# A change to a kernel

A Trainium2 kernel in raw Bass. Each change is traced through the code before it is run; then its result is given, and at the end why.

## The inputs

From the reference program:

~~~python
D_MODEL = 1024
BATCH = 1
SEQ = 512
DEPTH = 2
N_MIXERS = 2
N_SUBLAYERS = 3
ATTN_HEADS = 8
ATTN_HEAD_DIM = D_MODEL // (2 * ATTN_HEADS)
ATTN_V_DIM = 2 * ATTN_HEAD_DIM
Q_BLOCK = 128
NUM_BUCKETS = 32
MAX_DISTANCE = 128
HGRN_EXPAND = 128
HGRN_HEADS = D_MODEL // HGRN_EXPAND
HGRN_FORGET_DIM = HGRN_HEADS * HGRN_EXPAND
HGRN_HEAD_V = D_MODEL // HGRN_HEADS
HGRN_CHUNK = 64
D_FF = 2816
N_ATTN_LAYERS = (DEPTH + 1) // 2
N_HGRN_LAYERS = DEPTH // 2
EPS = 1e-6
DEPTH_2 = 1
GLA_HEADS = 4
GLA_DK = 48
GLA_DV = 96
GLA_GATE_RANK = 16
GLA_GATE_NORM = 16.0
GLA_CHUNK = 64
DSA_HEADS = 6
DSA_DH = 64
IDX_HEADS = 4
IDX_DIM = 32
TOPK_MAX = 256
QUERY_BLOCK = 128
POOL_GROUPS = 4
POOL_GC = 64
POOL_WINDOWS = (2, 4, 8, 16)
REL_BUCKETS = 32
REL_MAX_DIST = 128
GLA_W = GLA_HEADS * GLA_DV
DSA_W = DSA_HEADS * DSA_DH
POOL_W = POOL_GROUPS * POOL_GC
D_MIX = GLA_W + DSA_W + POOL_W
IN_COLS = sum(IN_SIZES)
_drawn_inputs = setup_inputs
def setup_inputs(seed=0):
    out = dict(first_inputs(seed))
    for name, value in second_inputs(seed + 1).items():
        if name != "x":
            out[name + "_2"] = value
    return out
def setup_inputs(seed=0):
    import zlib
    import numpy as np
    out = dict(_drawn_inputs(seed))
    spreads = {}
    factors = {'norm_g': 4.046,
     'attn_q_gain': 8.0,
     'attn_k_gain': 8.0,
     'attn_subln_gain': 8.0,
     'hgrn_out_gain': 25.08,
     'gla_gate_b_2': 18.137,
     'gla_norm_g_2': 22.685,
     'rel_bias_2': 64.0,
     'pool_scale_2': 18.654,
     'norm_g_2': 3.616,
     'gla_gate_w2_2': 3.954}
    for name, (base, spread) in spreads.items():
        noise = np.random.default_rng([zlib.crc32(name.encode()), seed]).standard_normal(out[name].shape)
        drawn = base * np.exp(spread * noise) if base else spread * noise
        out[name] = jnp.asarray(drawn.astype(out[name].dtype))
    for name, factor in factors.items():
        out[name] = (out[name] * factor).astype(out[name].dtype)
    return out
~~~

## The kernel

This version passes the check below. Parts that the changes do not touch are left out, as marked.

~~~python
from contextlib import ExitStack
import concourse.bass as bass
from concourse import mybir
P = 128
T = 512
D = 1024
KD = D // P
TT = T // P
FF = 2816
KF = FF // P
KH = KF // 2
SLOT = KH * P
EPS = 1e-6
HEADS = 8
HD = 64
LEVELS = 7
GH, GK, GV = 4, 48, 96
DH = 6
IH = 4
TOPK = 128
LAMBDA_INIT = 0.2
NEG = -1.0e30
LOW = -3.0e38
ALU = mybir.AluOpType
ACT = mybir.ActivationFunctionType
F32 = mybir.dt.float32
F32R = mybir.dt.float32r
AX_X = mybir.AxisListType.X
SIZES = (("gq", 192), ("gk", 192), ("gv", 384), ("gz", 16), ("ggate", 384), ("dq", 384), ("dk", 384),
# ... lines 30 to 51 left out
SECOND = second_blocks()
NATURAL = ("gv", "dv")
UP, DOWN = 2 * KF, 2 * KD
FIRST = {}
# ... lines 56 to 60 left out
BLOCKS = _at
def tiles_of(n):
    for f in ("F0", "F1", "F2", "F3"):
        if FIRST[f] + UP <= n < FIRST[f] + UP + DOWN:
            return KH
    return 9 if n >= FIRST["OUT"] else KD
class Line:
    def __init__(self, eng, own):
        self.eng, self.own, self.count, self.last, self.i, self.per = eng, own, {}, None, None, {}
    def __call__(self, ins, sem=None):
        sem = sem or self.own
        ins.then_inc(sem, 1)
        self.count[sem.name] = self.count.get(sem.name, 0) + 1
        self.last = sem
        return ins
    def value(self, sem):
        n = self.count.get(sem.name, 0)
        per = self.per.get(sem.name, 0)
        return self.i * per + n if self.i is not None and per else n
    def settle(self):
        if self.last is not None:
            self.eng.wait_ge(self.last, self.value(self.last))
# ... lines 83 to 96 left out
def program(nc, x, c, ada_w, ada_b, norm_g, ffn_w_in, ffn_w_down, attn_w_qkv, attn_w_o, attn_q_gain,
# ... lines 98 to 101 left out
    with ctx:
        def sb(name, shape, dt=F32, where=ctx):
            return where.enter_context(nc.sbuf_tensor(name, shape, dt))
        def sem(name):
            return ctx.enter_context(nc.semaphore(name))
# ... lines 107 to 112 left out
        ada = sb("ada", [P, 4, D])
        ada_sum = sb("ada_sum", [P, D])
        ident = sb("ident", [P, P])
        ones = sb("ones", [P, P])
# ... lines 117 to 120 left out
        cact = sb("cact", [P, KD])
# ... lines 122 to 124 left out
        sumsq = sb("sumsq", [P, T])
# ... lines 126 to 128 left out
        tmp = sb("tmp", [P, 4, T])
# ... lines 130 to 161 left out
        masks = sb("masks", [P, 8, P], F32, ph)
        hE, hqE, hkE, hP = (ada[:, i, :].rearrange("p (a n) -> p a n", n=T) for i in range(4))
        heG, hqG = tmp[:, 2, :], tmp[:, 3, :]
        hkd = sb("hkd", [P, T], F32, ph)
        hkn = sb("hkn", [P, T], F32, ph)
        hst = (rows[:, 0, :], rows[:, 1, :], hkn[:, 3 * P:4 * P])
        ho = ada_sum[:, 0:T]
        zero = ada_sum[:, T:2 * T]
        reset = ada_sum[:, 0:T]
        ph.close()
        ph = ExitStack()
# ... lines 173 to 181 left out
        s2 = sb("s2", [P, 3, 1, T], F32, ph)
        spare = ada[:, :, :].rearrange("p a (b n) -> p (a b) n", n=T)
        work, at2 = spare[:, 0:6, :], spare[:, 6:8, :]
        o2 = ada_sum[:, :].rearrange("p (a n) -> p a n", n=T)
        gE = s2[:, :, 0, :]
        poolw = sb("poolw", [P, 2, P], F32, ph)
# ... lines 188 to 194 left out
        B = [ctx.enter_context(nc.psum_tensor(f"bank{i}", [P, T], F32)) for i in range(8)]
        bias_dram = nc.dram_tensor("bias_scratch", (2, 8, P, 640), F32)
# ... lines 197 to 201 left out
        used = sem("used")
        ada_used = sem("ada_used")
        ada_done = sem("ada_done")
        setup = sem("setup")
        setup2 = sem("setup2")
# ... lines 207 to 212 left out
        sum_ready = sem("sum_ready")
        rms_ps = sem("rms_ps")
        rstd_ready = sem("rstd_ready")
        t_ready = sem("t_ready")
        hhi_ready = sem("hhi_ready")
# ... lines 218 to 295 left out
        def norm_col(i, j):
            return cols[:, 0, 8 * i + j:8 * i + j + 1]
        C_C, C_HG, C_LB, C_SUB, C_PS, C_QG, C_KG, C_GB, C_GN, C_AB = 64, 72, 80, 88, 89, 91, 92, 93, 95, 96
        L_EPS, L_ONE, L_NLAM, L_ZERO = 0, 1, 2, 3
# ... lines 300 to 313 left out
        def plus(i, per, base):
            return base if i is None else i * per + base
        HORDER = [("q", j) for j in range(8)] + [("v", j) for j in range(8)] + \
                 [("g", j) for j in range(8)] + [("f", j) for j in range(8)]
        HCOL = {"q": 0, "f": 1, "v": 2, "g": 3}
        FFN = (("F0", 0, 0, 3, 6), ("F1", 0, 1, 9, 9), ("F2", 1, 0, 0, 0), ("F3", 1, 1, 0, 0))
        def landings(n):
            total = 0
            for m in range(n % 4, n + 1, 4):
                if m >= FIRST["OUT"]:
                    total += 2
                elif m >= FIRST["P2"]:
                    total += len(SECOND[m - FIRST["P2"]][2])
                else:
                    total += 1
            return 16 * total
        def tmp_out(t):
            return tmp[:, 2 * (t % 2):2 * (t % 2) + 2, :]
        def load_ada(pool, q, kk, l, col, i=None):
            if q or kk >= 4:
                pool.wait_ge(ada_used, plus(i, 8, 8 * q + kk - 3))
            pool.dma_start(ada[:, kk % 4, :], ada_v[l, kk, :, col])\
                .then_inc((ada_landed if q < 3 else ada_landed_sw)[kk % 4], 16)
        def ada_loads(pool, q0, parts):
            with pool.Fori(0, parts) as i:
                for kk in range(8):
                    load_ada(pool, q0, kk, q0 // 9, bass.ds(plus(i, D, (q0 % 9) * D), D), i)
        def hgrn_pool(pool, line):
            g = nc.gpsimd
# ... lines 343 to 366 left out
        def level_at(n):
            return n // LEVELS * (LEVELS + 1) + n % LEVELS + 1
        def pv_h(h):
            return HEADS * TT + h
        def bias_tiles(act, dst, m, heads):
            src = bass.AP(tensor=bias_dram, offset=m * 8 * P * 640 + P - 1, ap=[[639, P], [P * 640, heads], [1, T]])
            act.dma_start(dst, src).then_inc(toep_in, 16)
        def split_hi(act, line, n, i=None):
            if n >= BLOCKS:
                return
            k = tiles_of(n)
            base = landings(n)
            act.wait_ge(landed[n % 4], plus(i, 16, base))
            if n >= 2:
                act.wait_ge(used, plus(i, 4, n - 1))
            if k == 9:
                line(nc.scalar.activation(w_hi[0:GV, n % 2, 0:GH * P], raw[0:GV, n % 4, 0:GH * P], ACT.Copy))
                line(nc.scalar.activation(w_hi[:, n % 2, GH * P:9 * P], raw[:, n % 4, GH * P:9 * P], ACT.Copy), hi_ready)
            else:
                line(nc.scalar.activation(w_hi[:, n % 2, 0:k * P], raw[:, n % 4, 0:k * P], ACT.Copy), hi_ready)
        def split_lo(dve, line, n, i=None):
            if n >= BLOCKS:
                return
            k = tiles_of(n)
            dve.wait_ge(hi_ready, plus(i, 4, n + 1))
            if k == 9:
                line(nc.vector.tensor_tensor(w_lo[0:GV, n % 2, 0:GH * P], raw[0:GV, n % 4, 0:GH * P],
                                             w_hi[0:GV, n % 2, 0:GH * P].bitcast(F32), ALU.subtract))
                line(nc.vector.tensor_tensor(w_lo[:, n % 2, GH * P:9 * P], raw[:, n % 4, GH * P:9 * P],
                                             w_hi[:, n % 2, GH * P:9 * P].bitcast(F32), ALU.subtract), lo_ready)
            else:
                line(nc.vector.tensor_tensor(w_lo[:, n % 2, 0:k * P], raw[:, n % 4, 0:k * P],
                                             w_hi[:, n % 2, 0:k * P].bitcast(F32), ALU.subtract), lo_ready)
        def residual_dve(dve, line, n, j, i=None):
            jj = plus(i, 2, j)
            dve.wait_ge(used, plus(i, 4, n + 1))
            bank = B[j % 2]
            xj = xT[:, bass.ds(jj, 1), :].rearrange("p a n -> p (a n)") if i is not None else xT[:, j, :]
            gc = gate_col[:, bass.ds(jj, 1)] if i is not None else gate_col[:, j:j + 1]
            line(nc.vector.scalar_tensor_tensor(out=xj, in0=bank[:, :], scalar=gc, in1=xj,
                                                op0=ALU.mult, op1=ALU.add), x_ready)
            dve.wait_ge(sq_ready, line.value(x_ready))
            line(nc.vector.tensor_tensor(sumsq[:, :], sumsq[:, :], sq[:, :], ALU.add), sum_ready)
        def residual_act(act, line, count, j, i=None):
            jj = plus(i, 2, j)
            act.wait_ge(x_ready, plus(i, 2, count))
            xj = xT[:, bass.ds(jj, 1), :].rearrange("p a n -> p (a n)") if i is not None else xT[:, j, :]
            line(nc.scalar.activation(sq[:, :], xj, ACT.Square), sq_ready)
        def product(pe, n, out_ap, xs, i=None, waits=None, rows_of=None):
# ... lines 416 to 428 left out
        H_TILES = [(h_hi[:, k, :], h_lo[:, k, :]) for k in range(KD)]
# ... lines 430 to 455 left out
        def norm_pe(pe, m):
            pe.wait_ge(sum_ready, KD * (m + 1))
            nc.tensor.matmul(B[5][:, :], ones[:, :], sumsq[:, :], start=True, stop=True).then_inc(rms_ps, 1)
        def norm_act(act, line, m, after):
            nc.scalar.preload_act_table_set("natural_log_exp_and_others")
            act.wait_ge(rms_ps, m + 1)
            line(nc.scalar.activation(lnt[:, :], B[5][:, :], ACT.Ln, bias=eps_c, scale=1.0 / D))
            line.settle()
            line(nc.scalar.activation(rstd[:, :], lnt[:, :], ACT.Exp, scale=-0.5), rstd_ready)
            if after:
                nc.scalar.preload_act_table(after)
            if m == 7:
                return
            for j in range(KD):
                act.wait_ge(t_ready, KD * m + j + 1)
                shift = mod[:, 24 * m + j:24 * m + j + 1] if m < 6 else small[:, 7:8]
                line(nc.scalar.activation(h_hi[:, j, :], tmp[:, j % 4, :], ACT.Identity, bias=shift), hhi_ready)
        def norm_dve(dve, line, m):
            if m < 6:
                line(nc.vector.tensor_scalar(scale_col[:, :], mod[:, 24 * m + 8:24 * m + 16], 1.0, None, ALU.add))
                line(nc.vector.tensor_scalar(gate_col[:, :], mod[:, 24 * m + 16:24 * m + 24],
                                             1.0 if m % 3 == 1 else 0.5, None, ALU.mult))
                line.settle()
                line(nc.vector.tensor_tensor(scale_col[:, :], scale_col[:, :], cols[:, 0, 8 * m:8 * m + 8], ALU.mult))
            else:
                line(nc.vector.tensor_copy(scale_col[:, :], cols[:, 0, 8 * m:8 * m + 8]))
                line(nc.vector.memset(gate_col[:, :], 1.0))
            dve.wait_ge(rstd_ready, m + 1)
            line(nc.vector.memset(sumsq[:, :], 0.0))
            line.settle()
            if m == 7:
                return
            def lower(j):
                dve.wait_ge(hhi_ready, KD * m + j + 1)
                shift = mod[:, 24 * m + j:24 * m + j + 1] if m < 6 else small[:, 7:8]
                line(nc.vector.scalar_tensor_tensor(out=h_lo[:, j, :], in0=tmp[:, j % 4, :], scalar=shift,
                                                    in1=h_hi[:, j, :].bitcast(F32), op0=ALU.add,
                                                    op1=ALU.subtract), h_ready)
            for j in range(KD):
                if j >= 4:
                    dve.wait_ge(h_ready, KD * m + j - 3)
                line(nc.vector.scalar_tensor_tensor(out=tmp[:, j % 4, :], in0=xT[:, j, :],
                                                    scalar=scale_col[:, j:j + 1], in1=rstd[:, :],
                                                    op0=ALU.mult, op1=ALU.mult), t_ready)
                if j:
                    lower(j - 1)
            lower(KD - 1)
        NORM_OF = {"F0": 0, "QKV": 1, "F1": 2, "F2": 3, "HIN": 4, "F3": 5, "P2": 6}
        RES_OF = {"F0": 1, "WO": 2, "F1": 3, "F2": 4, "HO": 5, "F3": 6, "OUT": 7}
        def ffn_pe(pe, name, fidx, q0, parts):
            n0 = FIRST[name]
            hb = KD * NORM_OF[name]
            def up(n, i, m, with_ada):
                for s in range(2):
                    pe.wait_ge(g_ready, plus(i, 2, 1 + KF * fidx + 2 * m + s))
                    for b in range(2):
                        product(pe, n + 2 * s + b, B[2 * s + b][:, :], H_TILES, i,
                                (h_ready, hb + 1) if s == b == 0 else None)
                if with_ada:
                    ada_pe(pe, q0 + m, i)
            if parts:
                with pe.Fori(0, parts) as i:
                    up(n0, i, 0, True)
            with pe.Fori(0, KF // 2 - parts) as i:
                up(n0 + 4 * parts, i, parts, False)
            pe.wait_ge(g_ready, 2 + KF * (fidx + 1))
            xb = KD * RES_OF[name]
            with pe.Fori(0, KD // 2) as i:
                for s in range(2):
                    pe.wait_ge(x_ready, plus(i, 2, xb + s - 1))
                    bank = B[s][:, :]
                    for b in range(2):
                        n = n0 + UP + 2 * s + b
                        pe.wait_ge(lo_ready, plus(i, 4, n + 1))
                        for k in range(KH):
                            f = b * KH + k
                            wh, wl = w_hi[:, n % 2, k * P:(k + 1) * P], w_lo[:, n % 2, k * P:(k + 1) * P]
                            nc.tensor.matmul(bank, wh, g_hi[:, f, :], start=(f == 0), stop=False)
                            nc.tensor.matmul(bank, wh, g_lo[:, f, :], start=False, stop=False)
                            last = nc.tensor.matmul(bank, wl, g_hi[:, f, :], start=False, stop=(f == KF - 1))
                        last.then_inc(used, 1)
        def ada_pe(pe, q, i=None):
            pe.wait_ge(ada_used, plus(i, 8, 8 * q + 8))
            for j in range(KD):
                col = B[4][:, bass.ds(plus(i, 8, 8 * q + j), 1)] if i is not None else B[4][:, 8 * q + j:8 * q + j + 1]
                last = nc.tensor.matmul(col, ada_sum[:, j * P:(j + 1) * P], ones[:, 0:1], start=True, stop=True)
            last.then_inc(ada_done, 1)
        def ada_dve(dve, line, q, kk, i=None):
            if q < 3:
                dve.wait_ge(ada_landed[kk % 4], 16 * (2 * q + kk // 4 + 1))
            else:
                dve.wait_ge(ada_landed_sw[kk % 4], plus(i, 32, 16 * (2 * (q - 3) + kk // 4 + 1)))
            if kk == 0:
                if q or i is not None:
                    dve.wait_ge(ada_done, plus(i, 1, q))
                line(nc.vector.tensor_scalar(ada_sum[:, :], ada[:, 0, :], cact[:, 0:1], None, ALU.mult), ada_used)
            else:
                dve.wait_ge(ada_used, plus(i, 8, 8 * q + kk))
                line(nc.vector.scalar_tensor_tensor(out=ada_sum[:, :], in0=ada[:, kk % 4, :],
                                                    scalar=cact[:, kk:kk + 1], in1=ada_sum[:, :],
                                                    op0=ALU.mult, op1=ALU.add), ada_used)
        def ada_take(dve, line, q0, parts):
            dve.wait_ge(ada_done, q0 + parts)
            a, b = 8 * q0, 8 * (q0 + parts)
            m = min(b, P)
            if a < m:
                line(nc.vector.tensor_tensor(mod[:, a:m], B[4][:, a:m], cols[:, 1, a:m], ALU.add))
            if b > P:
                line(nc.vector.tensor_tensor(mod[:, P:b], B[4][:, P:b], cols[:, 0, C_AB:C_AB + b - P], ALU.add))
            line.settle()
        def ffn_act(act, line, name, fidx, parts):
            n0 = FIRST[name]
            def up(n, i, m):
                for s in range(2):
                    split_hi(act, line, n + 2 * s + 1, i)
                    split_hi(act, line, n + 2 * s + 2, i)
                    f0 = KF * fidx + 2 * m + s
                    act.wait_ge(used, plus(i, 4, n + 2 * s + 2))
                    if f0:
                        act.wait_ge(gt_ready, plus(i, 2, f0))
                    line(nc.scalar.activation(sq[:, :], B[2 * s][:, :], ACT.Silu), silu_ready)
                    act.wait_ge(gt_ready, plus(i, 2, f0 + 1))
                    fi = g_hi[:, bass.ds(plus(i, 2, 2 * m + s), 1), :].rearrange("p a n -> p (a n)")
                    line(nc.scalar.activation(fi, tmp[:, s, :], ACT.Copy), ghi_ready)
            if n0 == 0:
                up(n0, None, 0)
            k = 1 if n0 == 0 else 0
            line.loop(k, KF // 2 - 1, lambda i: up(n0 + 4 * k, i, k), ((hi_ready, 4), (silu_ready, 2), (ghi_ready, 2)))
            up(n0 + 4 * (KF // 2 - 1), None, KF // 2 - 1)
            xb = KD * RES_OF[name]
            def down(n, i, m):
                for s in range(2):
                    split_hi(act, line, n + 2 * s + 1, i)
                    split_hi(act, line, n + 2 * s + 2, i)
                    residual_act(act, line, xb + 2 * m + s + 1, 2 * m + s, i)
            line.loop(0, KD // 2 - 1, lambda i: down(n0 + UP, i, 0), ((hi_ready, 4), (sq_ready, 2)))
            down(n0 + UP + 4 * (KD // 2 - 1), None, KD // 2 - 1)
        def ffn_dve(dve, line, name, fidx, q0, parts):
            n0 = FIRST[name]
            def up(n, i, m, with_ada):
                for s in range(2):
                    split_lo(dve, line, n + 2 * s + 1, i)
                    if with_ada:
                        for kk in ((0, 1, 2), (5, 6, 7))[s]:
                            ada_dve(dve, line, q0 + m, kk, i)
                    split_lo(dve, line, n + 2 * s + 2, i)
                    f0 = KF * fidx + 2 * m + s
                    dve.wait_ge(silu_ready, plus(i, 2, f0 + 1))
                    dve.wait_ge(g_ready, plus(i, 2, f0 + 2))
                    line(nc.vector.tensor_tensor(tmp[:, s, :], sq[:, :], B[2 * s + 1][:, :], ALU.mult), gt_ready)
                    if with_ada:
                        for kk in ((3, 4), ())[s]:
                            ada_dve(dve, line, q0 + m, kk, i)
                    dve.wait_ge(ghi_ready, plus(i, 2, f0 + 1))
                    f = bass.ds(plus(i, 2, 2 * m + s), 1)
                    line(nc.vector.tensor_tensor(g_lo[:, f, :].rearrange("p a n -> p (a n)"), tmp[:, s, :],
                                                 g_hi[:, f, :].rearrange("p a n -> p (a n)").bitcast(F32),
                                                 ALU.subtract), g_ready)
            per = ((lo_ready, 4), (gt_ready, 2), (g_ready, 2))
            line.loop(0, parts, lambda i: up(n0, i, 0, True), per + ((ada_used, 8),))
            line.loop(parts, KF // 2 - 1, lambda i: up(n0 + 4 * parts, i, parts, False), per)
            up(n0 + 4 * (KF // 2 - 1), None, KF // 2 - 1, False)
            if parts:
                ada_take(dve, line, q0, parts)
            def down(n, i, m):
                for s in range(2):
                    split_lo(dve, line, n + 2 * s + 1, i)
                    split_lo(dve, line, n + 2 * s + 2, i)
                    residual_dve(dve, line, n + 2 * s + 1, 2 * m + s, i)
            line.loop(0, KD // 2 - 1, lambda i: down(n0 + UP, i, 0), ((lo_ready, 4), (x_ready, 2), (sum_ready, 2)))
            down(n0 + UP + 4 * (KD // 2 - 1), None, KD // 2 - 1)
        def back_pe(pe, name, ybase, tiles, rows_of=None, pair=None):
            xb = KD * RES_OF[name]
            for j in range(KD):
                if j >= 2:
                    pe.wait_ge(x_ready, xb + j - 1)
                if j == 0:
                    pe.wait_ge(y_ready, ybase)
                xs = [tuple(half[0:(rows_of[k] if rows_of else P)] for half in (pair or y_pair)(k)) for k in range(tiles)]
                product(pe, FIRST[name] + j, B[j % 2][:, :], xs, rows_of=rows_of)
        def back_act(act, line, name):
            for j in range(KD):
                split_hi(act, line, FIRST[name] + j + 1)
                residual_act(act, line, KD * RES_OF[name] + j + 1, j)
        def back_dve(dve, line, name):
            for j in range(KD):
                split_lo(dve, line, FIRST[name] + j + 1)
                residual_dve(dve, line, FIRST[name] + j, j)
        def score_bank(u, comps, cc):
            return B[3 + (cc if comps == 2 else u % 2)]
        def rows_pe(pe, base, heads, comps, q_of, k_of, v_of, o_rows, ready, extra):
            n = heads * TT
            at = at1 if comps == 2 else at2
            def step(u):
                if u < n:
# ... lines 651 to 657 left out
                    for cc in range(comps):
                        last = nc.tensor.matmul(score_bank(u, comps, cc)[:, 0:w], q_of(h, cc)[:, i * P:(i + 1) * P],
                                                k_of(h, cc)[:, 0:w], start=True, stop=True)
                    last.then_inc(S_ps, 1)
                if 2 <= u < n + 2:
# ... lines 663 to 689 left out
        def a_of(comps):
            return s1 if comps == 2 else s2
        def m_col(u, cc):
            return small[:, 24 + 2 * (u % 3) + cc:25 + 2 * (u % 3) + cc]
        def l_col(u, cc):
            return small[:, 32 + 2 * (u % 3) + cc:33 + 2 * (u % 3) + cc]
# ... lines 696 to 741 left out
            def step(u):
                if u < n:
                    maxima(u)
                if 1 <= u < n + 1:
                    weights(u - 1)
                for lag, f in extra:
                    if u >= lag and u - lag < n and (u - lag) % TT == TT - 1:
                        f((u - lag) // TT)
# ... lines 750 to 774 left out
        DRAIN = 10
        def head_out_act(act, line, m, osb, osq, pv):
            act.wait_ge(pv_done, pv)
            if m:
                act.wait_ge(o_ss, m)
                act.wait_ge(y_t, m)
            line(nc.scalar.activation(osb, B[6][:, :], ACT.Copy))
            line(nc.scalar.activation(osq, B[6][:, :], ACT.Square), o_sq)
        def head_rs_act(act, line, m, bank, ors):
            act.wait_ge(o_ss, m + 1)
            if m:
                act.wait_ge(y_t, m)
            line(nc.scalar.activation(ors, bank[:, :], ACT.Ln, bias=eps_c, scale=1.0 / P))
            line.settle()
            line(nc.scalar.activation(ors, ors, ACT.Exp, scale=-0.5), o_rs)
        def head_hi_act(act, line, m, hi, y):
            act.wait_ge(y_t, m + 1)
            line(nc.scalar.activation(hi, y, ACT.Copy), y_hi)
        def head_out_dve(dve, line, m, osb, gain, ors, y, gate=None, y1=None):
            dve.wait_ge(o_rs, m + 1)
            dve.wait_ge(y_ready, m)
            if gate is None:
                line(nc.vector.scalar_tensor_tensor(out=y, in0=osb, scalar=gain, in1=ors,
                                                    op0=ALU.mult, op1=ALU.mult), y_t)
            else:
                line(nc.vector.scalar_tensor_tensor(out=y1, in0=osb, scalar=gain, in1=ors,
                                                    op0=ALU.mult, op1=ALU.mult))
                line.settle()
                line(nc.vector.tensor_tensor(y, y1, gate, ALU.mult), y_t)
        def head_lo_dve(dve, line, m, hi, lo, y):
            dve.wait_ge(y_hi, m + 1)
            line(nc.vector.tensor_tensor(lo, y, hi.bitcast(F32), ALU.subtract), y_ready)
        O2 = 2 * HEADS + GH
        STEP_AT = (0, 1, 3, 4)
        def passes(heads, blocks, steps_at):
            out, u = [], 0
            for g in range(heads + 1):
                for half in range(2 * blocks):
                    b = g * blocks + half // 2 if g < heads else None
                    st = None
                    if g and half in steps_at:
                        st, u = u, u + 1
                    out.append((b, half % 2, st))
            return out
        def attention_pe(pe):
            n0 = FIRST["QKV"]
            def sums(h):
                pe.wait_ge(o_sq, h + 1)
                if h:
                    pe.wait_ge(o_rs, h)
                nc.tensor.matmul(B[7][:, :], ones[:, :], osq1[:, :], start=True, stop=True).then_inc(o_ss, 1)
            def aux(b):
                pe.wait_ge(headsq, b + 1)
                if b:
                    pe.wait_ge(headrs, b)
                if b % 3 < 2:
                    nc.tensor.matmul(B[2][:, :], halves[:, :], sq[:, :], start=True, stop=True).then_inc(headss, 1)
                else:
                    for c_ in range(TT):
                        s = slice(c_ * P, (c_ + 1) * P)
                        last = nc.tensor.transpose(B[2][:, s], avT[:, s], ident[:, :])
                    last.then_inc(headss, 1)
            def ready(pe, h):
                pe.wait_ge(headn, 2 * h + 2)
                pe.wait_ge(headrs, 3 * h + 3)
# ... lines 840 to 842 left out
            for b, half, st in passes(HEADS, 3, STEP_AT):
                if b is not None:
                    if half == 0 and b >= 2:
                        pe.wait_ge(headsq, b - 1)
                    product_part(pe, n0 + b, B[b % 2], half, (h_ready, KD + 1) if b == 0 else None)
                    if half == 0 and b:
                        aux(b - 1)
                if b is None and st == TT * (HEADS - 1):
                    aux(3 * HEADS - 1)
                if st is not None:
                    step(st)
            for u in range(HEADS * TT, HEADS * TT + DRAIN):
# ... lines 855 to 870 left out
            def copy(b):
                h = b // 3
                act.wait_ge(used, n0 + b + 1)
                if b:
                    act.wait_ge(headss, b)
                if h >= 2:
                    act.wait_ge(S_ps, TT * (h - 1))
                if b % 3 < 2:
                    line(nc.scalar.activation((aq, ak)[b % 3][:, h % 2, :], B[b % 2][:, :], ACT.Copy))
                    line(nc.scalar.activation(sq[:, :], B[b % 2][:, :], ACT.Square), headsq)
                else:
                    line(nc.scalar.activation(avT[:, :], B[b % 2][:, :], ACT.Copy), headsq)
# ... lines 883 to 901 left out
            def norm(b):
                if b % 3 == 2:
                    return
                dst = (aq, ak)[b % 3][:, (b // 3) % 2, :]
                gain = qg_c if b % 3 == 0 else cols[:, 0, C_KG:C_KG + 1]
                dve.wait_ge(headrs, b + 1)
                line(nc.vector.scalar_tensor_tensor(out=dst, in0=dst, scalar=gain, in1=rstd[:, :],
                                                    op0=ALU.mult, op1=ALU.mult), headn)
# ... lines 910 to 924 left out
        def value_in(act, line, m, bank):
            if m >= 2:
                act.wait_ge(vt_ps, m - 1)
            line(nc.scalar.activation(tmp[:, m % 2, :], bank[:, :], ACT.Copy), epi_free)
        def value_turn(pe, m, copied):
            pe.wait_ge(epi_free, copied)
            if m >= 2:
                pe.wait_ge(vt_out, m - 1)
            for c_ in range(TT):
                s = slice(c_ * P, (c_ + 1) * P)
                last = nc.tensor.transpose(B[6 + m % 2][:, s], tmp[:, m % 2, s], ident[:, :])
            last.then_inc(vt_ps, 1)
        def value_out(act, line, m, dst):
            act.wait_ge(vt_ps, m + 1)
            line(nc.scalar.activation(dst, B[6 + m % 2][:, :].rearrange("p (t n) -> p t n", n=P), ACT.Copy), vt_out)
        def hin_pe(pe):
            n0 = FIRST["HIN"]
            for b, (kind, j) in enumerate(HORDER):
                if 4 <= b < 28:
                    pe.wait_ge(epi_free, b - 3)
                elif b >= 28:
                    pe.wait_ge(f_arg, b - 27)
                product(pe, n0 + b, B[b % 4][:, :], H_TILES, waits=(h_ready, KD * 4 + 1) if b == 0 else None)
                if b and HORDER[b - 1][0] == "v":
                    value_turn(pe, HORDER[b - 1][1], b)
# ... lines 950 to 1007 left out
        def hgrn_pe(pe):
# ... lines 1009 to 1028 left out
            def output(h, v):
                n = h * nlev + v
                if v == 0:
                    if h:
                        pe.wait_ge(o_sq, HEADS + h)
                    nc.tensor.matmul(B[6][:, :], ones[:, :], zero[:, :], start=True, stop=False, skip_group_check=True)
                pe.wait_ge(lv_P, n + 1)
                for c_ in range(TT):
                    s = slice(c_ * P, (c_ + 1) * P)
                    last = nc.tensor.matmul(B[6][:, s], hv[:, c_, h * P:(h + 1) * P], hP[:, n % 2, s],
                                            start=False, stop=False, skip_group_check=True)
                last.then_inc(lv_O, 1)
            for h in range(HEADS):
# ... lines 1042 to 1070 left out
                if h:
                    pe.wait_ge(o_rs, HEADS + h)
                nc.tensor.matmul(B[7][:, :], ones[:, :], sq[:, :], start=True, stop=True).then_inc(o_ss, 1)
        def hgrn_act(act, line):
            def finish_a(h):
                head_out_act(act, line, HEADS + h, ho[:, :], sq[:, :], pv_h(h) + 1)
                head_rs_act(act, line, HEADS + h, B[7], rstd[:, :])
            def finish_b(h):
                head_hi_act(act, line, HEADS + h, h_hi[:, h, :], tmp[:, 0, :])
# ... lines 1080 to 1111 left out
            def dist(h, v):
                n = h * LEVELS + v
                if n >= 2:
                    dve.wait_ge(lv_k, n - 1)
                    dve.wait_ge(lv_q, n - 1)
                half = 1 << v
                Gv = hG[:, h, :].rearrange("p (b w) -> p b w", w=2 * half)
                ref = Gv[:, :, half - 1:half].broadcast_to((P, T // (2 * half), 2 * half))
                line(nc.vector.tensor_tensor(hE[:, n % 2, :].rearrange("p (b w) -> p b w", w=2 * half), Gv, ref,
                                             ALU.subtract), lv_D)
            def query(h, v):
                n = h * LEVELS + v
                dve.wait_ge(lv_E, n + 1)
                if n >= 2:
                    dve.wait_ge(lv_S, level_at(n - 2))
                line(nc.vector.tensor_tensor(hqE[:, n % 2, :], hq[:, h, :], hE[:, n % 2, :], ALU.mult), lv_q)
            def mask(h, v):
                n = h * nlev + v
                dve.wait_ge(lv_S, n + 1)
                if n >= 2:
                    dve.wait_ge(lv_O, n - 1)
                m = masks[:, v:v + 1, :].broadcast_to((P, TT, P))
                line(nc.vector.tensor_tensor(hP[:, n % 2, :].rearrange("p (c t) -> p c t", t=P),
                                             B[n % 2][:, :].rearrange("p (c t) -> p c t", t=P), m, ALU.mult), lv_P)
            def finish(h):
                head_out_dve(dve, line, HEADS + h, ho[:, :], cols[:, 0, C_HG + h:C_HG + h + 1], rstd[:, :], tmp[:, 0, :],
                             hg[:, h, :], tmp[:, 1, :])
                head_lo_dve(dve, line, HEADS + h, h_hi[:, h, :], h_lo[:, h, :], tmp[:, 0, :])
# ... lines 1140 to 1167 left out
        GATES = ("ggate", "dgate", "pgate")
# ... lines 1169 to 1201 left out
        def y_pair(k):
            return (h_hi[:, k, :], h_lo[:, k, :]) if k < KD else (y8_hi[:, :], y8_lo[:, :])
        def y_act(act, line, m, tile, r=P):
            act.wait_ge(y_t, m + 1)
            line(nc.scalar.activation(y_pair(tile)[0][0:r], tmp[0:r, 0, :], ACT.Copy), y_hi)
        def y_dve(dve, line, m, tile, r=P):
            dve.wait_ge(y_hi, m + 1)
            hi, lo = y_pair(tile)
            line(nc.vector.tensor_tensor(lo[0:r], tmp[0:r, 0, :], hi[0:r].bitcast(F32), ALU.subtract), y_ready)
        def values_before(b):
            return HEADS + sum(kind in NATURAL for kind, _, _ in SECOND[:b])
        def second_pe(pe):
# ... lines 1214 to 1230 left out
            for t in range(2):
# ... lines 1232 to 1257 left out
                for r in range(2):
# ... lines 1259 to 1275 left out
                    if h:
                        pe.wait_ge(o_rs, M2 + h)
                    t_.matmul(B[3][:, :], ones[0:GV, :], sq[0:GV, :], start=True, stop=True).then_inc(o_ss, 1)
            for t in range(2):
                pe.wait_ge(pl_d, t + 1)
                t_.matmul(B[2][:, :] if t else B[5][:, :], poolw[:, t, :], work[:, 4 + t, :],
                          start=True, stop=True).then_inc(pl_y, 1)
            pe.wait_ge(y_ready, M2 + GH + 2)
            for i in range(1, TT):
# ... lines 1285 to 1368 left out
            def out_pair(h):
                if h % 2 == 0:
                    return
                act.wait_ge(pv_done, PV2 + GH + TT * (h + 1))
                act.wait_ge(y_t, M2 + GH + 2 + h // 2)
                line(s_.activation(o2[:, (h // 2) % 2, :], B[6][:, :], ACT.Copy), o_sq)
            def hi_pair(h):
                if h % 2:
                    y_act(act, line, M2 + GH + 2 + h // 2, 4 + h // 2)
# ... lines 1378 to 1380 left out
        def second_dve(dve, line):
            v_ = nc.vector
            n0 = FIRST["P2"]
            for b in range(len(SECOND)):
                split_lo(dve, line, n0 + b + 1)
            dve.wait_ge(gl_z, 1)
            dve.wait_ge(phase_const, 2)
# ... lines 1388 to 1499 left out
            def gate_pair(h):
                if h % 2 == 0:
                    return
                m = M2 + GH + 2 + h // 2
                dve.wait_ge(o_sq, O2 + h // 2 + 1)
                dve.wait_ge(y_ready, m)
                line(v_.tensor_tensor(tmp[:, 0, :], o2[:, (h // 2) % 2, :], z["dgate"][:, h // 2, :], ALU.mult), y_t)
            def lo_pair(h):
                if h % 2:
                    y_dve(dve, line, M2 + GH + 2 + h // 2, 4 + h // 2)
# ... lines 1510 to 1513 left out
        def _(sp):
            sp.dma_start(x_rows[:, :, :], x[0].rearrange("(t p) d -> p t d", p=P)).then_inc(setup2, 16)
            def slot(n, k):
                return raw[:, n % 4, 0:k * P].rearrange("p (k n) -> p k n", n=P)
            def load(n, src, i=None, k=KD):
                if n >= 4 or i is not None:
                    sp.wait_ge(lo_ready, plus(i, 4, n - 3))
                sp.dma_start(slot(n, k), src).then_inc(landed[n % 4], 16)
            for q in range(3):
                for kk in range(8):
                    load_ada(sp, q, kk, 0, slice(q * D, (q + 1) * D))
            def feed_forward(name, l, s, q0, parts):
                n0 = FIRST[name]
                def up(n, i, m, with_ada):
                    for b in range(4):
                        col = bass.ds(plus(i, 2 * P, m * 2 * P + (b // 2) * P + (b % 2) * FF), P)
                        load(n + b, up_v[l, s, :, :, col], i)
                k = 0
                if n0 == 0:
                    up(0, None, 0, True)
                    k = 1
                if parts > k:
                    with sp.Fori(0, parts - k) as i:
                        up(n0 + 4 * k, i, k, True)
                    k = parts
                with sp.Fori(0, KF // 2 - k) as i:
# ... lines 1540 to 1543 left out
            def plain(name, view, count, width=None):
                with sp.Fori(0, count // 4) as i:
                    for b in range(4):
                        load(FIRST[name] + b, view[:, :, bass.ds(plus(i, 4 * P, b * P), P)], i)
# ... lines 1548 to 1556 left out
            for b, (kind, j) in enumerate(HORDER):
                col = HCOL[kind] * D + j * P
                load(FIRST["HIN"] + b, hin_v[0][:, :, col:col + P])
            plain("HO", ho_v[0], KD)
            feed_forward(*FFN[3])
            extra = 0
            for b, (kind, t, pieces) in enumerate(SECOND):
                n = FIRST["P2"] + b
                sp.wait_ge(lo_ready, n - 3)
                for m, (col, width, at) in enumerate(pieces):
                    sp.dma_start(slot(n, KD)[:, :, at:at + width],
                                 in2_v[0][:, :, col:col + width]).then_inc(landed[n % 4], 16)
            for j in range(KD):
                n = FIRST["OUT"] + j
# ... lines 1571 to 1583 left out
        def _(pool):
# ... lines 1585 to 1592 left out
            line.settle()
            line(g.memset(ones[:, :], 1.0))
            line.settle()
            line(g.memset(halves[:, :], 0.0))
# ... lines 1597 to 1615 left out
            def small_load(dst, src):
                pool.dma_start(dst, src).then_inc(setup, 16)
# ... lines 1618 to 1638 left out
            small_load(lamb[:, :, :], attn_lambda[0].rearrange("(a r) d -> a r d", a=1).broadcast_to((P, 4, HD)))
            ada_loads(pool, 3, 6)
            ada_loads(pool, 9, 9)
            hgrn_pool(pool, line)
            pool.wait_ge(used, FIRST["P2"])
            second_pool(pool, line)
        @block.scalar
        def _(act):
            line = Line(act, act_own)
            s = nc.scalar
            act.wait_ge(const_ready, 1)
            act.wait_ge(cols_ready, 1)
            line(s.activation(cact[:, :], cols[:, 0, C_C:C_C + 8], ACT.Silu), cact_ready)
            act.wait_ge(cols_ready, 2)
            nc.scalar.preload_act_table_set("natural_log_exp_and_others")
            line(s.activation(small[:, 44:46], small[:, 42:44], ACT.Exp), cact_ready)
            line(s.activation(small[:, 48:56], small[:, 8:16], ACT.Exp), cact_ready)
            act.wait_ge(bias_sb, 4)
            for m, heads in ((0, HEADS), (1, DH)):
                act.dma_start(bias_dram.ap()[m, 0:heads, :, :],
                              bias_row[0:heads, m:m + 1, :].broadcast_to((heads, P, 640))).then_inc(bias_out, 16)
            for j in range(KD):
                act.wait_ge(x_ready, j + 1)
                line(s.activation(sq[:, :], xT[:, j, :], ACT.Square), sq_ready)
            norm_act(act, line, 0, ACT.Silu)
            split_hi(act, line, 0)
            act.wait_ge(bias_out, 32)
            ffn_act(act, line, "F0", 0, 6)
            norm_act(act, line, 1, None)
            bias_tiles(act, toep1[:, :, :], 0, HEADS)
            attention_act(act, line)
            back_act(act, line, "WO")
            norm_act(act, line, 2, ACT.Silu)
            ffn_act(act, line, "F1", 1, 9)
            norm_act(act, line, 3, ACT.Silu)
            ffn_act(act, line, "F2", 2, 0)
            norm_act(act, line, 4, None)
            act.dma_start(masks[:, :, :], level_masks.rearrange("p (l t) -> p l t", t=P)).then_inc(toep_in, 16)
            hin_act(act, line)
            hgrn_act(act, line)
            back_act(act, line, "HO")
            norm_act(act, line, 5, ACT.Silu)
            ffn_act(act, line, "F3", 3, 0)
            norm_act(act, line, 6, None)
            second_act(act, line)
            back_act(act, line, "OUT")
            norm_act(act, line, 7, None)
            for t in range(TT):
                act.wait_ge(fin_ps, t + 1)
                if t >= 2:
# ... lines 1689 to 1692 left out
        def _(dve):
# ... lines 1694 to 1703 left out
            line(v.tensor_scalar(qg_c, cols[:, 0, C_QG:C_QG + 1], HD ** -0.5, None, ALU.mult))
            line(v.tensor_scalar(subg_c, cols[:, 0, C_SUB:C_SUB + 1], 1.0 - LAMBDA_INIT, None, ALU.mult))
            for col in (41, 46):
                line(v.memset(small[:, col:col + 1], 0.0), g_ready)
            line.settle()
            line(v.memset(small[:, 47:48], 0.0), cols_ready)
            for m, heads in ((0, HEADS), (1, DH)):
                dve.wait_ge(bias_ps, 2 * m + 1)
                line(v.tensor_copy(bias_row[0:heads, m, 0:T], B[0 + m][0:heads, :]), bias_sb)
                dve.wait_ge(bias_ps, 2 * m + 2)
                line(v.tensor_copy(bias_row[0:heads, m, T:640], B[2 + m][0:heads, 0:P]), bias_sb)
            dve.wait_ge(cact_ready, 3)
            line(v.tensor_tensor(small[:, 56:57], small[:, 45:46], small[:, 44:45], ALU.subtract))
            line(v.reciprocal(small[:, 16:24], small[:, 48:56]))
            line.settle()
            line(v.tensor_scalar(nlam_c, small[:, 56:57], LAMBDA_INIT, None, ALU.subtract))
            line(v.tensor_tensor(small[:, 48:56], small[:, 48:56], small[:, 16:24], ALU.mult))
            line.settle()
            line(v.tensor_tensor(lb_c, small[:, 48:56], small[:, 48:56], ALU.subtract))
            line.settle()
            line(v.tensor_scalar(lb1_c, lb_c, -1.0, 1.0, ALU.mult, ALU.add))
            for j in range(KD):
                dve.wait_ge(x_turned, j + 1)
                line(v.tensor_copy(xT[:, j, :], B[j % 4][:, :]), x_ready)
                dve.wait_ge(sq_ready, j + 1)
                line(v.tensor_tensor(sumsq[:, :], sumsq[:, :], sq[:, :], ALU.add), sum_ready)
            for q in range(3):
                for kk in range(8):
                    ada_dve(dve, line, q, kk)
            ada_take(dve, line, 0, 3)
            norm_dve(dve, line, 0)
            split_lo(dve, line, 0)
            dve.wait_ge(bias_out, 32)
            ffn_dve(dve, line, "F0", 0, 3, 6)
            norm_dve(dve, line, 1)
            attention_dve(dve, line)
            back_dve(dve, line, "WO")
            norm_dve(dve, line, 2)
            ffn_dve(dve, line, "F1", 1, 9, 9)
            norm_dve(dve, line, 3)
            ffn_dve(dve, line, "F2", 2, 0, 0)
            norm_dve(dve, line, 4)
            hin_dve(dve, line)
            hgrn_dve(dve, line)
            back_dve(dve, line, "HO")
            norm_dve(dve, line, 5)
            ffn_dve(dve, line, "F3", 3, 0, 0)
            norm_dve(dve, line, 6)
            second_dve(dve, line)
            back_dve(dve, line, "OUT")
            norm_dve(dve, line, 7)
            for j in range(KD):
                line(v.scalar_tensor_tensor(out=xT[:, j, :], in0=xT[:, j, :], scalar=scale_col[:, j:j + 1],
                                            in1=rstd[:, :], op0=ALU.mult, op1=ALU.mult), fin_t)
        @block.tensor
        def _(pe):
# ... lines 1760 to 1764 left out
            for m, heads in ((0, HEADS), (1, DH)):
                rb = table[:, 640 + 8 * m:640 + 8 * m + heads]
                t.matmul(B[0 + m][0:heads, :], rb, table[:, 0:T], start=True, stop=True).then_inc(bias_ps, 1)
                t.matmul(B[2 + m][0:heads, 0:P], rb, table[:, T:640], start=True, stop=True).then_inc(bias_ps, 1)
            pe.wait_ge(bias_sb, 4)
            pe.wait_ge(setup2, 16)
# ... lines 1771 to 1805 left out
def bucket_table():
    import math
    import numpy as np
    dist = 511 - np.arange(640)
    d = np.maximum(dist, 0)
    large = 16 + (np.log(np.maximum(d, 1).astype(np.float32) / 16) / math.log(128 / 16) * 16).astype(np.int32)
    bucket = np.where(d < 16, d, np.minimum(large, 31))
    bucket = np.where(dist < 0, 32, bucket)
    return (np.arange(33)[:, None] == bucket[None, :]).astype(np.float32)
def halving_masks():
    import numpy as np
    s, t = np.arange(128)[:, None], np.arange(128)[None, :]
    m = np.zeros((128, 8, 128), np.float32)
    for v in range(7):
        half = 1 << v
        m[:, v, :] = (s // (2 * half) == t // (2 * half)) & (s % (2 * half) < half) & (t % (2 * half) >= half)
    m[:, 7, :] = s == t
    return m.reshape(128, 1024)
def window_counts():
    import numpy as np
    w = np.array([[2, 4], [8, 16]], np.float32)
    out = np.zeros((128, 2, 16), np.float32)
    for t in range(2):
        for g in range(2):
            out[64 * g:64 * g + 64, t, :] = 1.0 / np.minimum(np.arange(16) + 1, w[t, g])
    return out
_INS = ['x', 'c', 'ada_w', 'ada_b', 'norm_g', 'ffn_w_in', 'ffn_w_down', 'attn_w_qkv', 'attn_w_o', 'attn_q_gain',
# ... lines 1833 to 1835 left out
def kernel(**inputs):
# ... lines 1837 to 1844 left out
    for name, a in feeds:
        arrays[f"in_{name}"] = a
        args.append(nc.dram_tensor(f"in_{name}", a.shape, _mybir.dt.from_np(a.dtype), kind="ExternalInput").ap())
    args.append(nc.dram_tensor("out_0", (1, T, D), F32, kind="ExternalOutput").ap())
# ... lines 1849 to 1852 left out
~~~

## The check

Each version is built for the chip and then run in the instruction-level simulator with its race detector on. The run must end, and the outputs must be finite and agree with the reference within bounds. A version can fail by a data race, a semaphore race, a deadlock, NaN or inf, wrong values, a read of memory that it has not written, or a refusal by the build. The simulator fills memory that was never written with NaN and refuses most reads of bytes that still belong to an earlier tile. The race detector takes semaphore waits and drains, with what follows from them, as order. Queue order serves between TensorE's matmuls and transposes, except in the row-tile case below; on another engine it does not order a compute instruction's write after an earlier compute instruction's read, whatever the distance. It also counts as data races, when nothing orders them, two engines on one PSUM bank and 32-partition quadrant, reads included; two matmuls from different row tiles of one tiling mode into one bank and quadrant; and two Pool instructions in which different Q7 cores both read or both write the same 16 partitions, the cores being counted from each operand's start partition. A wait on an engine's compute instruction covers its earlier compute instructions. Most reads of SBUF or PSUM bytes last written under another tensor's name are refused, padding included.

## Change 1, to the kernel above

~~~diff
--- before.py
+++ after.py
@@ -480,9 +480,10 @@
             else:
                 line(nc.vector.tensor_copy(scale_col[:, :], cols[:, 0, 8 * m:8 * m + 8]))
                 line(nc.vector.memset(gate_col[:, :], 1.0))
+            dve.wait_ge(rms_ps, m + 1)
+            line(nc.vector.memset(sumsq[:, :], 0.0))
+            line.settle()
             dve.wait_ge(rstd_ready, m + 1)
-            line(nc.vector.memset(sumsq[:, :], 0.0))
-            line.settle()
             if m == 7:
                 return
             def lower(j):
@@ -538,21 +539,26 @@
             pe.wait_ge(ada_used, plus(i, 8, 8 * q + 8))
             for j in range(KD):
                 col = B[4][:, bass.ds(plus(i, 8, 8 * q + j), 1)] if i is not None else B[4][:, 8 * q + j:8 * q + j + 1]
-                last = nc.tensor.matmul(col, ada_sum[:, j * P:(j + 1) * P], ones[:, 0:1], start=True, stop=True)
+                last = nc.tensor.matmul(col, ada_total(q)[:, j * P:(j + 1) * P], ones[:, 0:1], start=True, stop=True)
             last.then_inc(ada_done, 1)
+        def ada_total(q):
+            return tmp[:, 0:2, :].rearrange("p a n -> p (a n)") if q == 1 else ada_sum[:, :]
         def ada_dve(dve, line, q, kk, i=None):
+            total = ada_total(q)
             if q < 3:
                 dve.wait_ge(ada_landed[kk % 4], 16 * (2 * q + kk // 4 + 1))
             else:
                 dve.wait_ge(ada_landed_sw[kk % 4], plus(i, 32, 16 * (2 * (q - 3) + kk // 4 + 1)))
             if kk == 0:
-                if q or i is not None:
+                if q == 2:
+                    dve.wait_ge(ada_done, 1)
+                elif q > 2:
                     dve.wait_ge(ada_done, plus(i, 1, q))
-                line(nc.vector.tensor_scalar(ada_sum[:, :], ada[:, 0, :], cact[:, 0:1], None, ALU.mult), ada_used)
+                line(nc.vector.tensor_scalar(total, ada[:, 0, :], cact[:, 0:1], None, ALU.mult), ada_used)
             else:
                 dve.wait_ge(ada_used, plus(i, 8, 8 * q + kk))
-                line(nc.vector.scalar_tensor_tensor(out=ada_sum[:, :], in0=ada[:, kk % 4, :],
-                                                    scalar=cact[:, kk:kk + 1], in1=ada_sum[:, :],
+                line(nc.vector.scalar_tensor_tensor(out=total, in0=ada[:, kk % 4, :],
+                                                    scalar=cact[:, kk:kk + 1], in1=total,
                                                     op0=ALU.mult, op1=ALU.add), ada_used)
         def ada_take(dve, line, q0, parts):
             dve.wait_ge(ada_done, q0 + parts)
@@ -1725,14 +1731,15 @@
             for j in range(KD):
                 dve.wait_ge(x_turned, j + 1)
                 line(v.tensor_copy(xT[:, j, :], B[j % 4][:, :]), x_ready)
+                ada_dve(dve, line, 0, j)
                 dve.wait_ge(sq_ready, j + 1)
                 line(v.tensor_tensor(sumsq[:, :], sumsq[:, :], sq[:, :], ALU.add), sum_ready)
-            for q in range(3):
+            split_lo(dve, line, 0)
+            for q in (1, 2):
                 for kk in range(8):
                     ada_dve(dve, line, q, kk)
             ada_take(dve, line, 0, 3)
             norm_dve(dve, line, 0)
-            split_lo(dve, line, 0)
             dve.wait_ge(bias_out, 32)
             ffn_dve(dve, line, "F0", 0, 3, 6)
             norm_dve(dve, line, 1)
~~~

### Trace

1. Inventory of the hunks, in order.
   - `norm_dve`: the `sumsq` memset and its settle move ahead of the `rstd_ready` wait, behind a new `dve.wait_ge(rms_ps, m + 1)`. Touches `sumsq`, `rms_ps`, `rstd_ready`.
   - `ada_pe`: the stationary operand becomes `ada_total(q)`. Touches `tmp[:, 0:2, :]`, `ada_sum`, `B[4]`.
   - `ada_total` is new: `tmp[:, 0:2, :]` as [128, 1024] for q = 1, `ada_sum` otherwise.
   - `ada_dve`: it writes `total`. The `ada_done` wait is dropped for q = 1, is 1 for q = 2, and is `plus(i, 1, q)` above that.
   - DVE block: `ada_dve(dve, line, 0, j)` enters the x loop, the later loop covers q = 1, 2, and `split_lo(dve, line, 0)` moves from after `norm_dve(0)` to before the q = 1, 2 loop. Touches `hi_ready`, `lo_ready`, `w_lo`, `ada_used`, `ada_landed`.

2. `norm_dve`, m = 0. Could the memset clear `sumsq` while PE still reads it? `norm_pe` issues the matmul that reads `sumsq` with `.then_inc(rms_ps, 1)`, and the memset waits for `rms_ps` at 1. An increment attached to the matmul itself fires on its completion, so the read is over. For m = 7 the wait asks for 8, and `norm_pe(7)` would supply it by the same m + 1 pattern.

3. `norm_dve`, the settle. `scale_col` and `gate_col` are written just before, and the first `t_ready` instruction reads `scale_col`. `line.settle()` waits on `self.last`, the memset on DVE's own semaphore, and that covers the earlier DVE instructions. `rstd` is still read only after `rstd_ready` at m + 1. This hunk closes.

4. `ada_total` operands. For q = 1 the view joins two adjacent rows of 512 floats of `tmp`, so it is a contiguous [128, 1024] in SBUF, legal for VectorE output and input and for the stationary slices of 128 columns. The closure is called only after its definition. In the looped calls q is 3 or more (`q0 + m` with q0 = 3 or 9), so these never select `tmp`.

5. `ada_dve`, waits. With q = 0, kk = 0 there is no wait, and `ada_sum` has no earlier PE reader in the printed lines. With q = 1, kk = 0 the target is `tmp`, while PE may still read `ada_sum` for q = 0. With q = 2, kk = 0 the write to `ada_sum` waits for `ada_done` at 1, which is q = 0's last matmul. With q = 3, i = 0 the wait is 3. `ada_take(dve, line, 0, 3)` waits for `ada_done` at 3 before `norm_dve(0)` writes `tmp`. Whether setup code uses `tmp` beforehand lies in left-out lines and stays open.

6. The x loop, trip j = 0. DVE copies `B[0]` to `xT`, `x_ready` = 1. `ada_dve(0, 0)` waits for `ada_landed[0]` at 16, which SP issues with no wait for kk < 4, and raises `ada_used` to 1. `cact` is covered by the earlier `dve.wait_ge(cact_ready, 3)`. Then `sq_ready` at 1: ACT squares after `x_ready` at 1. No stall.

7. The x loop, trip j = 4. `ada_dve(0, 4)` waits for `ada_landed[0]` at 16·(0 + 1 + 1) = 32. SP's kk = 4 load waits for `ada_used` at 0 + 4 − 3 = 1, met since j = 0. It also waits for `ada_used` at 4, met after j = 3. Trip j = 7 waits for `ada_landed[3]` at 32, SP's load needs `ada_used` at 4, and the DVE wait is `ada_used` at 7, met by j = 6. Each `sumsq` add follows a `sq_ready` wait, and ACT's square followed `x_ready`, whose copy came after the previous add. ACT's overwrite of `sq` is ordered the same way. This loop runs through.

8. The moved `split_lo(dve, line, 0)`. Its first line after `tiles_of` is `dve.wait_ge(hi_ready, plus(i, 4, n + 1))`, with i None and n = 0, so `hi_ready` must reach 1. Who raises it? `split_hi(act, line, 0)` ends with `line(nc.scalar.activation(w_hi[:, n % 2, 0:k * P], ...), hi_ready)`. Where does ACT reach that call?

9. The scalar block is printed whole up to that point: the `sq_ready` loop, then `norm_act(act, line, 0, ACT.Silu)`, then `split_hi(act, line, 0)`. The diff leaves this order alone. Inside `norm_act` with m = 0, ACT waits for `rms_ps` at 1, computes `lnt` and `rstd`, then runs `for j in range(KD)` with `act.wait_ge(t_ready, KD * m + j + 1)`. At j = 0 it needs `t_ready` at 1.

10. Who raises `t_ready`? In `norm_dve` the instruction that writes `tmp[:, j % 4, :]` ends in `t_ready`. `norm_dve(dve, line, 0)` now stands after `split_lo(dve, line, 0)`, the q = 1, 2 loop and `ada_take`. DVE is one in-order stream, and its wait for `hi_ready` stops everything behind it.

11. Could another increment satisfy either wait? The visible uses count `hi_ready` as exactly one per block n, with the threshold n + 1, so the first increment is block 0's. The ACT instructions before `split_hi(0)` go to `cact_ready`, `bias_out`, `sq_ready`, `rstd_ready`, `hhi_ready` or ACT's own semaphore. `t_ready` at 1 likewise belongs to m = 0, j = 0. An early increment of either in left-out lines would upset the counts of the version that passes.

12. The cycle can be followed with values. DVE finishes the x loop with `x_ready` = 8, `sum_ready` = 8, `ada_used` = 8, then stands at `hi_ready` ≥ 1 with `hi_ready` = 0. ACT stands at `t_ready` ≥ 1 with `t_ready` = 0, or earlier at `rms_ps` ≥ 1 if the left-out PE lines put the ada matmuls for q = 1, 2 before `norm_pe(0)`. In that case PE waits for `ada_used` at 16, which DVE never raises. Either way no engine moves on. Before the change, `norm_dve(0)` came first, ACT got its eight `t_ready` increments, and `split_hi(0)` preceded the need.

13. Weighing. The open question about `tmp` in step 5 concerns q = 1 writes, which come behind the blocked `split_lo(0)` and are never executed. The `sumsq` move and the x loop close. The circular wait of steps 8 to 12 occurs on every schedule and comes before any other suspected place. The forecast is a deadlock between DVE at `hi_ready` and ACT before its `split_hi(0)`.

Verdict before the run: it deadlocks (chance of passing: 2 in 100).

### Result

The version deadlocked.

~~~text
DeadlockException: Deadlock detected!
simulate(): machine quiescent with 54 timeline(s) still parked — deadlock:
  core 0 I-14167: parked on SemWait { wait: SyncWait { sync_type: semaphore, id: 115, ant_name: Some("ada_used"), wait_mode: sem_ge_reg, wait_value: None, wait_reg: Some("Pool_tmp_943") }, receive_overhead_ns: 8 }
  core 0 I-1454: parked on SemWait { wait: SyncWait { sync_type: semaphore, id: 126, ant_name: Some("rms_ps"), wait_mode: sem_ge_imm, wait_value: Some(1), wait_reg: None }, receive_overhead_ns: 8 }
  core 0 I-4148: parked on SemWait { wait: SyncWait { sync_type: semaphore, id: 112, ant_name: Some("hi_ready"), wait_mode: sem_ge_imm, wait_value: Some(1), wait_reg: None }, receive_overhead_ns: 7 }
[cut]
~~~

## Trying a fix

Steps 8 to 12 found this fault. I-4148 waits for `hi_ready` at 1, DVE's wait in the moved `split_lo(dve, line, 0)`; I-1454 waits for `rms_ps` at 1, ACT's in `norm_act`. The call must return behind `norm_dve(dve, line, 0)`, which supplies `t_ready`. The message is cut.

~~~diff
--- before.py
+++ after.py
@@ -1735,5 +1735,4 @@
                 dve.wait_ge(sq_ready, j + 1)
                 line(v.tensor_tensor(sumsq[:, :], sumsq[:, :], sq[:, :], ALU.add), sum_ready)
-            split_lo(dve, line, 0)
             for q in (1, 2):
                 for kk in range(8):
@@ -1741,4 +1740,5 @@
             ada_take(dve, line, 0, 3)
             norm_dve(dve, line, 0)
+            split_lo(dve, line, 0)
             dve.wait_ge(bias_out, 32)
             ffn_dve(dve, line, "F0", 0, 3, 6)
~~~

DVE can now raise `ada_used` to 24 and supply every `t_ready` increment before it asks for `hi_ready`, so ACT reaches `split_hi(act, line, 0)`. The early `q = 0` sum, the second total in `tmp` and the early `sumsq` memset stay. Their order holds in the printed lines. The remaining risk is a left-out setup use of `tmp` or `ada_sum`, which the deadlock could have hidden; it looks small. Chance of passing: 88 in 100.

The patched version passed the check.

The run confirms in the simulator (no chip run) that putting `split_lo` back cures the deadlock; no hunk was tested alone. It gives up the early block-0 split. "must return" is too strong: by the code, `split_hi` before `norm_act` with `split_lo` behind the q = 1, 2 loop also breaks the cycle. "every `t_ready` increment" is false: only norm 0's eight precede DVE's `hi_ready` wait.

## Why change 1 failed

Besides the cycle through `norm_act`, the code holds a second one, through SP. SP issues all 24 `load_ada` calls before block 0's load. For q = 1, kk = 4 it needs `ada_used` at 8 + 4 − 3 = 9, but DVE stops at 8, so block 0's load is never issued and `split_hi` would lack `landed[0]` even if ACT reached it first. The patch breaks both cycles, since DVE now passes the ada loops and `norm_dve(0)` before it waits for block 0. The same order protected the first kernel.

The rule comes from the code: a wait must not precede, on its own queue, work its incrementer needs. ACT and DVE are strict FIFO, per the Trainium skill's PSUM page, so a chip would hang too (not run).

The trace in hindsight. The forecast was right. Steps 8 to 10 decided it, and step 12's second branch, resting on left-out PE lines, matches ACT's parked `rms_ps` wait. One step is false. Step 7, on SP's kk = 4 load: "It also waits for `ada_used` at 4"; `load_ada` has one such wait, at 4 − 3 = 1, and the 4 belongs to DVE's wait in `ada_dve`. Step 5's "With q = 0, kk = 0 there is no wait" holds for `ada_done` alone: the wait for `ada_landed[0]` at 16 stands, as step 6 says. The trace missed the SP cycle. Step 5's open doubt on `tmp` is settled for the simulator, since the patched version keeps those q = 1 writes and passes.

To carry over. When a wait is moved earlier on an in-order queue, follow its incrementer back through every queue, DMA issuers included, and check that none of them needs a later instruction of the waiting engine.
